# A change to a kernel

A Trainium2 kernel in raw Bass. Each change is traced through the code before it is run; then its result is given, and at the end why.

## The inputs

From the reference program:

~~~python
D_MODEL = 2048
BATCH = 1
SEQ = 256
DEPTH = 1
N_MIXERS = 3
GRID_W = 64
BRANCH_W = D_MODEL
NORM_EPS = 1e-6
POOL_WINDOWS = (2, 4, 8, 16)
N_POOL_GROUPS = 4
POOL_GROUP_DIM = BRANCH_W // N_POOL_GROUPS
GLA_HEADS = 4
GLA_KEY_W = D_MODEL // 2
GLA_VAL_W = BRANCH_W
GLA_DK = GLA_KEY_W // GLA_HEADS
GLA_DV = GLA_VAL_W // GLA_HEADS
GLA_LOWRANK = 16
GLA_TAU = 16.0
GLA_CHUNK = 64
ATTN_HEAD_DIM = 128
ATTN_HEADS = BRANCH_W // ATTN_HEAD_DIM
ATTN_KV_HEADS = 4
ATTN_GROUP = ATTN_HEADS // ATTN_KV_HEADS
ATTN_Q_W = ATTN_HEADS * ATTN_HEAD_DIM
ATTN_KV_W = ATTN_KV_HEADS * ATTN_HEAD_DIM
ATTN_BLOCK = 128
ROPE_AXIS_DIM = ATTN_HEAD_DIM // 2
ROPE_THETA = 10000.0
DEPTH_2 = 2
CHUNK = 64
N_MIXERS_2 = 2
EPS = 1e-6
A_HEADS = 16
A_HEAD_DIM = 128
A_INNER = A_HEADS * A_HEAD_DIM
CONV_K = 4
B_HEADS = 16
B_HEAD_DIM = 128
B_INNER = B_HEADS * B_HEAD_DIM
LEFT_CHUNKS = 8
BAND = (LEFT_CHUNKS + 1) * CHUNK
REL_CLIP = 256
_drawn_inputs = setup_inputs
def setup_inputs(seed=0):
    out = dict(first_inputs(seed))
    for name, value in second_inputs(seed + 1).items():
        if name != "x":
            out[name + "_2"] = value
    return out
def setup_inputs(seed=0):
    import zlib
    import numpy as np
    out = dict(_drawn_inputs(seed))
    spreads = {}
    factors = {'b_mod': 3.402,
     'norm_w_2': 3.201,
     'a_out_norm_w_2': 5.351,
     'b_q_norm_w_2': 8.0,
     'b_k_norm_w_2': 8.0}
    for name, (base, spread) in spreads.items():
        noise = np.random.default_rng([zlib.crc32(name.encode()), seed]).standard_normal(out[name].shape)
        drawn = base * np.exp(spread * noise) if base else spread * noise
        out[name] = __import__('jax').numpy.asarray(drawn.astype(out[name].dtype))
    for name, factor in factors.items():
        out[name] = (out[name] * factor).astype(out[name].dtype)
    return out
~~~

## The kernel

This version passes the check below. Parts that the changes do not touch are left out, as marked.

~~~python
from contextlib import ExitStack
import numpy as np
import concourse.bass as bass
from concourse import mybir
F32 = mybir.dt.float32
F32R = mybir.dt.float32r
ACT = mybir.ActivationFunctionType
ALU = mybir.AluOpType
P = 128
D = 2048
T = 256
KT = D // P
GC = 512
GM = GC // P
SLAB_K = 2
SLABS = KT // SLAB_K
RAW_SLOTS = 4
HL_SLOTS = 8
AHEAD = 15
EPS = 1e-6
HEADS = 16
CHUNK = 64
BATCH = 4
WINDOWS = (2, 4, 8, 16)
PAD = 8
REL = 2 * T + 1
MASKED = -3e38
MOD_SLOTS = 4
U_SLOTS = 8
REACH = T // 2 + PAD
PAIRS = BATCH * (T + P)
GATES = 2 * KT
G_GRP, G_WOUT, G_A, G_AOUT, G_B, G_BOUT, G_END = 0, 4, 8, 24, 28, 44, 48
GRP_SLABS = GM // SLAB_K
HALF_SLABS = SLABS // 2
N_GRP = 4 * SLABS
N_GATE = 14
U_PIECES = 2 * KT
N_WOUT = N_GRP + 4 * GRP_SLABS
N_SLABS = N_WOUT + (G_END - G_WOUT) * SLABS
SLAB_J = 4
HALF = GC // 2
PLAIN = (0, 1, 2, 3, 4, 5, 6, 7)
SPLIT = (0, 1, 2, 4, 5, 6, 3, 7)
U_GRP = 0
U_WOUT = U_GRP + 4
U_A = U_WOUT + 2 * (G_A - G_WOUT)
U_AOUT = U_A + 2 * (G_AOUT - G_A)
U_B = U_AOUT + 2 * (G_B - G_AOUT)
U_BOUT = U_B + 7 * 4
O_H = KT
O_Z = O_H + 4
O_A = O_Z + KT
O_AO = O_A + 4
O_B = O_AO + KT
T_A = O_Z
T_B = T_A + 4
V_BMOD, V_PSC, V_FG, V_NW0, V_NW1, V_CONV = 0, 48, 64, 80, 96, 112
V_ONW, V_QNW, V_KNW, V_ALOG, V_DTB, V_END = 304, 305, 306, 307, 323, 339
C_ID, C_GT, C_ONE, C_UP, C_BD, C_M1, C_M2, C_END = 0, 128, 256, 384, 640, 768, 896, 1024
class Num:
    def __init__(self, c, var=None, mul=0):
        self.c, self.var, self.mul = c, var, mul
    def __add__(self, k):
        return Num(self.c + k, self.var, self.mul)
    def times(self, k):
        return Num(self.c * k, self.var, self.mul * k)
    @property
    def v(self):
        return self.c if self.var is None or self.mul == 0 else self.var * self.mul + self.c
class Own:
    def __init__(self, main):
        self.main, self.count, self.steps, self.loop_of = main, {}, [], None
    def also(self, sem):
        self.count[sem.name] = self.count.get(sem.name, Num(0)) + 1
        return sem
    def up(self, sem):
        self.also(sem)
        self.steps.append((sem, self.count[sem.name]))
        return sem
    def last(self, k=1):
        sem, n = self.steps[-k]
        return sem, n.v
    def reset(self):
        self.steps = [(self.main, self.count[self.main.name])]
    def enter(self, i, per):
        for s, k in per.items():
            self.count[s.name] = Num(self.count.get(s.name, Num(0)).c, i, k)
        self.loop_of = (dict(self.count), per)
        self.reset()
    def leave(self, times):
        was, per = self.loop_of
        rose = {n: self.count[n].c - was.get(n, Num(0)).c for n in self.count}
        told = {s.name: k for s, k in per.items()}
        assert {n: k for n, k in rose.items() if k} == told, (rose, told)
        for n in self.count:
            self.count[n] = Num(was[n].c + was[n].mul * times)
        self.reset()
def unit_of(g):
    if g < G_WOUT:
        return U_GRP + g
    if g < G_B:
        return U_WOUT + 2 * (g - G_WOUT)
    if g >= G_BOUT:
        return U_BOUT + 2 * (g - G_BOUT)
    i, k = divmod(g - G_B, 4)
    return U_B + 7 * i + (0, 2, 4, 5)[k]
def low_of(g, h):
    if g < G_AOUT:
        return 2 * (g - G_A) + h + 1
    i, k = divmod(g - G_B, 4)
    return 2 * (G_AOUT - G_A) + 6 * i + (0, 2, None, 4)[k] + h + 1
def first_half(g):
    return slab_of(Num(g)).c + (7 if g in (G_WOUT, G_A, G_AOUT, G_B, G_BOUT) else 4)
def slab_of(g):
    return g.times(SLABS) + (N_WOUT - G_WOUT * SLABS)
def scale_at(kt):
    return kt if kt < 5 else kt + 4 + (kt > 6)
def shift_at(kt):
    return 5 + kt if kt < 4 else 11 if kt == 4 else 16 + kt
GATE_SLOT = [k % 4 for k in range(28)] + [4, 5, 2, 3]
MOD_SLOT = [i % 4 for i in range(26)] + [4 + i % 2 for i in range(6)]
def gate_behind(n):
    if N_GATE <= n < N_GATE + 27:
        nine, k = divmod(n - N_GATE, 9)
        return 2 + 8 * nine + k if k < 8 else None
    return {9: 0, 11: 1, 47: 26, 48: 27, 49: 28, 50: 29, 52: 30, 53: 31}.get(n)
def mod_use(i):
    return MOD_SLOT[:i].count(MOD_SLOT[i])
def mod_before(i):
    return max(k for k in range(i) if MOD_SLOT[k] == MOD_SLOT[i])
def program(nc, weights, mod_w, x_t, c_d, vecs_d, consts_d, window_d, w_ab_d, bias_d, out_d):
    ctx = ExitStack()
    with ctx:
        top = [nc.sbuf_base + (-nc.sbuf_base) % 64]
        def at(name, shape, dtype, offset=None):
            size = int(np.prod(shape[1:])) * 4
            if offset is None:
                offset = top[0]
                top[0] += size + (-size) % 32
            return nc.alloc_sbuf_tensor_at(name, shape, dtype, offset=offset)
        def sem(name):
            return ctx.enter_context(nc.semaphore(name))
# ... lines 144 to 218 left out
        acc = ctx.enter_context(nc.psum_tensor("acc", [P, 2, 4 * T], F32))
        misc = ctx.enter_context(nc.psum_tensor("misc", [P, 2048], F32))
# ... lines 221 to 224 left out
        def tiles(t, n=4, w=T):
            return t[:, 0:n * w].rearrange("p (k t) -> p k t", k=n)
        def products_of(u):
            by = acc[:, u % 2].rearrange("p (m s t) -> p m s t", m=2, s=2)
            return by[:, :, 0], by[:, :, 1]
        def half_of(t, h):
            return t[:, 2 * T * h:2 * T * (h + 1)].rearrange("p (k t) -> p k t", k=2)
        def half_to(g, h):
            c = g - G_A
            if g >= G_B:
                return half_of((t0, k_s, None, t1)[(g - G_B) % 4], h)
            if c < 8:
                return half_of(t4, h)
            return vo[:, 4 * (c - 8) + 2 * h:4 * (c - 8) + 2 * h + 2] if c < 12 else half_of(gate_z[c - 12], h)
        l_d = [nc.dram_tensor(f"l{k}_d", (P, HEADS * w), F32).ap() for k, w in ((0, T), (1, P))]
        a_d = [nc.dram_tensor(f"a{k}_d", (P, HEADS * w), F32).ap() for k, w in ((0, T), (1, P))]
        bias_x = nc.dram_tensor("bias_x", (P, HEADS * T), F32).ap()
        x_d = nc.dram_tensor("x_d", (P, KT, T), F32).ap()
# ... lines 243 to 257 left out
        s_u = [sem(f"s_u{i}") for i in range(U_SLOTS)]
        s_u_used = [sem("s_u_used0"), sem("s_u_used1")]
        s_hu = sem("s_hu")
        s_u_sum = sem("s_u_sum")
# ... lines 262 to 273 left out
        s_stat = sem("s_stat")
        s_root = sem("s_root")
        s_var2 = sem("s_var2")
        s_x1 = sem("s_x1")
# ... lines 278 to 345 left out
        def _(sp):
            sp.dma_start(c_all[:], c_d.to_broadcast([P, D])).then_inc(s_c, 16)
            sp.dma_start(vecs[:], vecs_d).then_inc(s_vec, 16)
            def mod_block(i):
                if 4 <= i < 26 or i >= 28:
                    sp.wait_ge(s_mod_used, mod_before(i) + 1)
                elif i >= 26:
                    sp.wait_ge(s_pool, 2 if i == 26 else 4)
                slot = MOD_SLOT[i]
                to = mod_ring[:, slot] if slot < MOD_SLOTS else mod_late[:, slot - MOD_SLOTS]
                sp.dma_start(to, mod_w[i]).then_inc(s_mod[slot], 16)
            def u_piece(kt, half):
                slot = 2 * (kt % 4) + half
                if kt >= 4:
                    sp.wait_ge(s_u_used[half], kt - 3)
                row = (2 * kt + half) * P
                sp.dma_start(u_ring[:, slot], weights[row:row + P, :]).then_inc(s_u[slot], 16)
            def land(q, slot):
                sp.dma_start(raw[:, slot], weights[bass.ds((q + U_PIECES).times(P).v, P), :]
                             ).then_inc(s_raw[slot], 16)
            def piece(q):
                if q >= RAW_SLOTS:
                    sp.wait_ge(s_lo, q - RAW_SLOTS + 1)
                land(Num(q), q % RAW_SLOTS)
# ... lines 370 to 396 left out
            def slabs_between(a, b):
                with sp.Fori(a // 4, b // 4) as i:
                    for k in range(4):
                        sp.wait_ge(s_lo, Num(k - 3, i, 4).v)
                        land(Num(k, i, 4), k)
# ... lines 402 to 415 left out
            def x_again(j):
                pool.dma_start(xres[:, 4 * j:4 * j + 4], x_t[:, 4 * j:4 * j + 4]).then_inc(s_x_again[j], 16)
# ... lines 418 to 424 left out
                elif slot in GATE_SLOT[:k]:
                    pool.wait_ge(s_gate, max(m for m in range(k) if GATE_SLOT[m] == slot) + 1)
                else:
                    pool.wait_ge(s_pool, 4)
                row = (U_PIECES + N_SLABS + k) * P
                pool.dma_start(gate_tiles[slot], weights[row:row + P, :]).then_inc(s_gate_in[slot], 16)
                if k == 29:
                    for j in (0, 1):
                        pool.wait_ge(s_gate, 25 + j)
                        x_again(j)
            for j in (2, 3):
                pool.wait_ge(s_gate, 29 + j)
                x_again(j)
            pool.wait_ge(s_opnd, O_Z)
            pool.dma_start(ab_raw[:], w_ab_d.rearrange("p k c -> p (k c)")).then_inc(s_ab, 16)
            up = consts[:, C_UP:C_UP + T]
            up_tile = up[:, 0:P].unsqueeze(1).to_broadcast([P, BATCH, P])
            pool.wait_ge(s_ab_dve, 6)
            def decay_rows(i):
                for h in range(BATCH):
                    for b, w, at_ in ((0, T, h * T), (1, P, BATCH * T + h * P)):
                        col = b * HEADS + BATCH * i + h
                        pool.tensor_scalar(gu_t[:, at_:at_ + w], up[:, 0:w], decay[:, col:col + 1], None, ALU.mult
                                           ).then_inc(s_gu, 1)
            decay_rows(0)
            pool.wait_ge(s_opnd, O_A)
            pool.wait_ge(s_sq, 4 + 20)
            pool.dma_start(x_d, xres[:]).then_inc(s_xd, 16)
            for i in range(4):
                if i:
                    for k in range(2):
                        pool.wait_ge(s_ld[k], 16 * i)
                        pool.wait_ge(s_ad[k], 16 * i)
                pool.wait_ge(s_e, i + 1)
                for view in (dec_t[:, 0:BATCH * T].rearrange("p (h t) -> p h t", h=BATCH)[:, :, 0:P],
                             dec_t[:, BATCH * T:PAIRS].rearrange("p (h t) -> p h t", h=BATCH)):
                    pool.tensor_tensor(view, view, up_tile, ALU.mult).then_inc(s_em, 1)
                if i < 3:
                    pool.wait_ge(s_dm, i + 1)
                    decay_rows(i + 1)
                for tile, done, dst, sems in ((l_t, s_l, l_d, s_ld), (a_t, s_a, a_d, s_ad)):
                    pool.wait_ge(done, i + 1)
                    pool.dma_start(dst[0][:, BATCH * T * i:BATCH * T * (i + 1)], tile[:, 0:BATCH * T]
                                   ).then_inc(sems[0], 16)
                    pool.dma_start(dst[1][:, BATCH * P * i:BATCH * P * (i + 1)], tile[:, BATCH * T:PAIRS]
                                   ).then_inc(sems[1], 16)
            for k in range(2):
                pool.wait_ge(s_ld[k], 64)
            for k in range(2):
                pool.wait_ge(s_ad[k], 64)
            pool.wait_ge(s_xd, 16)
            block_mask = consts[:, C_BD:C_BD + P].rearrange("p (b t) -> p b t", b=4)
            def dense(out, compact, j):
                o = out[:, 0:8 * P].rearrange("p (n b t) -> p n b t", n=8, b=4)
                c = compact[:, 8 * j:8 * j + 8].unsqueeze(2).to_broadcast([P, 8, 4, 32])
                pool.tensor_tensor(o, c, block_mask.unsqueeze(1).to_broadcast([P, 8, 4, 32]), ALU.mult
                                   ).then_inc(s_dense, 1)
            def off_diagonal(col):
                mask = consts[:, col:col + P].unsqueeze(1).to_broadcast([P, BATCH, P])
                for half in range(2):
                    src = (l_x[:, 0:BATCH * T].rearrange("p (h t) -> p h t", h=BATCH)[:, :, 0:P] if half == 0 else
                           l_x[:, BATCH * T:PAIRS].rearrange("p (h t) -> p h t", h=BATCH))
                    out = t2[:, half * BATCH * P:(half + 1) * BATCH * P].rearrange("p (h t) -> p h t", h=BATCH)
                    pool.tensor_tensor(out, src, mask, ALU.mult).then_inc(s_dense, 1)
            for j in range(4):
                for k, (a, b) in enumerate(((0, BATCH * T), (BATCH * T, PAIRS))):
                    if j and k == 0:
                        pool.wait_ge(s_solve_pe, 8 * j - 2)
                    w = b - a
                    pool.dma_start(l_x[:, a:b], l_d[k][:, w * j:w * (j + 1)]).then_inc(s_lx[k], 16)
                for k in range(2):
                    pool.wait_ge(s_lx[k], 16 * (j + 1))
                off_diagonal(C_M1)
                if j == 0:
                    pool.wait_ge(s_inv, 1)
                    dense(t1, xc, 0)
                    pool.wait_ge(s_inv, 2)
                else:
                    pool.wait_ge(s_solve_pe, 8 * j - 1)
                dense(t0, yc, j)
                if j:
                    pool.wait_ge(s_solve_pe, 8 * j)
                for k, (a, b) in enumerate(((0, BATCH * T), (BATCH * T, PAIRS))):
                    w = b - a
                    pool.dma_start(a_x[:, a:b], a_d[k][:, w * j:w * (j + 1)]).then_inc(s_ax[k], 16)
                pool.wait_ge(s_solve_pe, 8 * j + 1)
                off_diagonal(C_M2)
                if j < 3:
                    pool.wait_ge(s_solve_pe, 8 * j + 3)
                    dense(t1, xc, j + 1)
            pool.dma_start(bias_x.rearrange("p (h s) -> h p s", h=HEADS),
                           bass.AP(tensor=bias_d.tensor, offset=bias_d.offset + P, ap=[[REL, HEADS], [-1, P], [1, T]])
                           ).then_inc(s_bx, 16)
            pool.wait_ge(s_solve_pe, 32)
            pool.dma_start(xres[:], x_d).then_inc(s_xb, 16)
            for j in range(4):
                if j:
                    pool.wait_ge(s_biased, j)
                else:
                    pool.wait_ge(s_x1, 5)
                    pool.wait_ge(s_bx, 16)
                pool.dma_start(t4[:], bias_x[:, BATCH * T * j:BATCH * T * (j + 1)]).then_inc(s_bias, 16)
        @block.tensor
        def _(pe):
            def by_channel(out, kt, end, wh, wl, xh, xl):
                for m in range(GM):
                    to = out[:, m * T:(m + 1) * T]
                    ch = slice(m * P, (m + 1) * P)
                    nc.tensor.matmul(to, wh[:, ch], xh, start=kt == 0 and m % 2 == 0, stop=False,
                                     skip_group_check=True)
                    nc.tensor.matmul(to, wh[:, ch], xl, start=False, stop=False, skip_group_check=True)
                    last = nc.tensor.matmul(to, wl[:, ch], xh, start=False, stop=end and m % 2 == 1,
                                            skip_group_check=True)
                return last
            def by_token(out, kt, end, wh, wl, xh, xl):
                for half in range(2):
                    to, t = out[:, half * GC:(half + 1) * GC], slice(half * P, (half + 1) * P)
                    nc.tensor.matmul(to, xh[:, t], wh, start=kt == 0, stop=False)
                    nc.tensor.matmul(to, xh[:, t], wl, start=False, stop=False)
                    last = nc.tensor.matmul(to, xl[:, t], wh, start=False, stop=end)
                return last
            def group(free, n0, par, slot0, hi, lo, kt0=0, slabs=SLABS, ready=None,
                      fillers=None, products=by_channel):
                if free is not None:
                    pe.wait_ge(s_free, free.v)
                for s in range(slabs):
                    slot = (slot0 + s) % HL_SLOTS
                    pe.wait_ge(s_lo, (n0 + (s + 1)).v)
                    for kk in range(SLAB_K):
                        kt = s * SLAB_K + kk
                        if ready and (kt == 0 or ready(kt) != ready(kt - 1)):
                            pe.wait_ge(s_opnd, ready(kt))
                        row = slice(kk * GC, (kk + 1) * GC)
                        last = products(acc[:, par], kt, kt == slabs * SLAB_K - 1, w_hi[:, slot, row],
                                        w_lo[:, slot, row], hi[:, kt0 + kt], lo[:, kt0 + kt])
                    last.then_inc(s_used, 1)
                    if fillers and s in fillers:
                        fillers[s]()
            def joined(g, op, ready=None, fillers=None, order=PLAIN):
                n0, u0 = slab_of(Num(g)).c, unit_of(g)
                for s in range(SLABS):
                    h, part = divmod(order[s], HALF_SLABS)
                    u, slot = u0 + h, (n0 + s) % HL_SLOTS
                    if part == 0:
                        pe.wait_ge(s_free, u - 1)
                    pe.wait_ge(s_lo, n0 + s + 1)
                    for kk in range(SLAB_J):
                        kt = part * SLAB_J + kk
                        if ready and h == 0 and (kt == 0 or ready(kt) != ready(kt - 1)):
                            pe.wait_ge(s_opnd, ready(kt))
                        for m in range(2):
                            to = acc[:, u % 2, m * GC:(m + 1) * GC]
                            ch = slice(kk * HALF + m * P, kk * HALF + (m + 1) * P)
                            nc.tensor.matmul(to, w_hi[:, slot, ch], op[:, kt], start=kt == 0, stop=False,
                                             skip_group_check=True)
                            last = nc.tensor.matmul(to[:, 0:T], w_lo[:, slot, ch], op[:, kt, 0:T], start=False,
                                                    stop=kt == KT - 1, skip_group_check=True)
                    last.then_inc(s_used, 1)
                    if fillers and s in fillers:
                        fillers[s]()
            def partition_sums(src, out, first=True, last=True):
                for k in range(4):
                    ins = nc.tensor.matmul(out, ones, src[:, k * T:(k + 1) * T],
                                           start=first and k == 0, stop=last and k == 3)
                if last:
                    ins.then_inc(s_stat, 1)
            def bank(b):
                return acc[:, b // 2, b % 2 * GC:(b % 2 + 1) * GC] if b < 4 else misc[:, (b - 4) * GC:(b - 3) * GC]
            def pair_of_banks(j):
                return acc[:, j] if j < 2 else misc[:, (j - 2) * 2 * GC:(j - 1) * 2 * GC]
            def u_part(kt, j):
                for half in range(2):
                    last = nc.tensor.matmul(bank(2 * j + half), vo[:, kt, half * P:(half + 1) * P],
                                            u_ring[:, 2 * (kt % 4) + j // 2, j % 2 * GC:(j % 2 + 1) * GC],
                                            start=kt == 0, stop=kt == KT - 1, skip_group_check=True)
                return last
            def u_ready(kt, half):
                pe.wait_ge(s_u[2 * (kt % 4) + half], 16 * (kt // 4 + 1))
            def u_first(kt):
                pe.wait_ge(s_hu, kt + 1)
                u_ready(kt, 0)
                u_part(kt, 0)
                u_part(kt, 1).then_inc(s_u_used[0], 1)
            def row_sums():
                pe.wait_ge(s_con, 16)
                pe.wait_ge(s_sums, 1)
                for half in range(2):
                    for k in range(4):
                        at_ = 2 * GC + T + half
                        nc.tensor.matmul(misc[:, at_:at_ + 1], t0[:, k * T + half * P:k * T + (half + 1) * P],
                                         ones[:, 0:1], start=k == 0, stop=k == 3)
                partition_sums(t0, misc[:, 2 * GC:2 * GC + T])
            def pool_windows(j):
                if j == 0:
                    pe.wait_ge(s_window, 16)
                pe.wait_ge(s_utok, j + 1)
                out = pair_of_banks(j)
                for m in range(GM):
                    ch = slice(m * P, (m + 1) * P)
                    nc.tensor.matmul(out[:, m * T:m * T + REACH], u_tok[:, j, 0, ch], window[:, j, 0],
                                     start=m % 2 == 0, stop=False, skip_group_check=True)
                    last = nc.tensor.matmul(out[:, (m + 1) * T - REACH:(m + 1) * T], u_tok[:, j, 1, ch],
                                            window[:, j, 1], start=False, stop=m % 2 == 1, skip_group_check=True)
                last.then_inc(s_pool, 1)
            for kt in range(4):
                u_first(kt)
                u_ready(kt, 1)
                u_part(kt, 2)
            row_sums()
            u_first(4)
            pe.wait_ge(s_root, 1)
            for kt in range(4):
                u_part(kt, 3).then_inc(s_u_used[1], 1)
            u_ready(4, 1)
            u_part(4, 2)
            u_part(4, 3).then_inc(s_u_used[1], 1)
            for kt in range(5, KT - 2):
                u_first(kt)
                u_ready(kt, 1)
                u_part(kt, 2)
                u_part(kt, 3).then_inc(s_u_used[1], 1)
            pe.wait_ge(s_hu, KT)
            for j in range(4):
                if j == 3:
                    pool_windows(0)
                for kt in (KT - 2, KT - 1):
                    if j % 2 == 0:
                        u_ready(kt, j // 2)
                    last = u_part(kt, j)
                    if j % 2 and kt == KT - 2:
                        last.then_inc(s_u_used[j // 2], 1)
                last.then_inc(s_u_sum, 1)
            for j in range(1, 4):
                pool_windows(j)
            def g_half(part, j):
                if part == 0:
                    pe.wait_ge(s_pooled, j + 1)
                for s in range(HALF_SLABS):
                    n = (part * 4 + j) * HALF_SLABS + s
                    slot = n % HL_SLOTS
                    pe.wait_ge(s_lo, n + 1)
                    for kk in range(SLAB_K):
                        kt = part * KT // 2 + s * SLAB_K + kk
                        if j == 0:
                            pe.wait_ge(s_opnd, kt + 1)
                        row = slice(kk * GC, (kk + 1) * GC)
                        last = by_channel(pair_of_banks(j), kt, kt == KT - 1, w_hi[:, slot, row], w_lo[:, slot, row],
                                          a_hi[:, kt], a_lo[:, kt])
                    last.then_inc(s_used, 1)
            for part in range(2):
                for j in range(4):
                    g_half(part, j)
            for j in range(4):
                if j < 2:
                    pe.wait_ge(s_silu_g, j + 1)
                group(Num(G_GRP + j - 1) if j > 1 else None, Num(N_GRP + j * GRP_SLABS), j % 2, j * GRP_SLABS,
                      b_hi, b_lo, kt0=4 * j, slabs=GRP_SLABS)
            def early_sums():
                pe.wait_ge(s_sums, 4)
                partition_sums(t3, misc[:, 0:T], last=False)
                pe.wait_ge(s_sums, 5)
                partition_sums(t4, misc[:, 512:512 + T], last=False)
            for j in range(4):
                joined(G_WOUT + j, a_op, ready=None if j else lambda kt: O_H + kt // 4 + 1,
                       fillers={6: early_sums} if j == 3 else None, order=PLAIN if j else SPLIT)
            def last_sums():
                pe.wait_ge(s_sq, 4 + 16)
                partition_sums(t0, misc[:, 0:T], first=False)
                pe.wait_ge(s_sq, 4 + 20)
                partition_sums(t1, misc[:, 512:512 + T], first=False)
            def operand_b(kt):
                return O_Z + kt + 1
            def pairs(lhs, rhs, done, also=None):
                for h in range(BATCH):
                    k = h * T
                    nc.tensor.matmul(misc[:, k:k + T], lhs(h, 0), rhs(h, 0, T), start=True, stop=also is None)
                    if also:
                        nc.tensor.matmul(misc[:, k + P:k + T], also, rhs(h, 1, P), start=False, stop=True)
                    k = BATCH * T + h * P
                    last = nc.tensor.matmul(misc[:, k:k + P], lhs(h, 1), rhs(h, 1, P), start=True, stop=True)
                last.then_inc(done, 1)
            def head_sums(n, src, at_=0):
                pe.wait_ge(s_sq2, n.v)
                for h in range(BATCH):
                    last = nc.tensor.matmul(misc[:, at_ + h * T:at_ + (h + 1) * T], ones, src[:, h * T:(h + 1) * T],
                                            start=True, stop=True)
                last.then_inc(s_nrm, 1)
            def split_sums(n):
                pe.wait_ge(s_ones, 1)
                pe.wait_ge(s_sql, n.v)
                for h in range(BATCH):
                    out, of = misc[:, h * T:(h + 1) * T], slice(h * T, (h + 1) * T)
                    nc.tensor.matmul(out, ones_r[:], sq_hi[:, of], start=True, stop=False)
                    last = nc.tensor.matmul(out, ones_r[:], sq_lo[:, of], start=False, stop=True)
                last.then_inc(s_nrm, 1)
            def query_sums(i):
                if i:
                    pe.wait_ge(s_a, i)
                head_sums(Num(2 * i + 1), t2)
            def log_decays(i):
                pe.wait_ge(s_rinv, 2 * i + 1)
                pe.wait_ge(s_gu, 8 * i + 8)
                later = consts[:, C_GT:C_GT + P]
                def rhs(h, half, w):
                    k = h * T if half == 0 else BATCH * T + h * P
                    return gu_t[:, k:k + w]
                pairs(lambda h, half: later, rhs, s_dm, also=ones)
            def key_products(i, q, done):
                def rhs(h, half, w):
                    return q[:, h * T + half * P:h * T + half * P + w]
                pairs(lambda h, half: k_n[:, h * T + half * P:h * T + half * P + P], rhs, done)
            def key_key(i):
                pe.wait_ge(s_qkn, 2 * i + 2)
                key_products(i, k_n, s_kk)
            def key_query(i):
                pe.wait_ge(s_l, i + 1)
                key_products(i, q_n, s_qk)
            def decay_and_beta():
                pe.wait_ge(s_ab_lo, 1)
                pe.wait_ge(s_opnd, operand_b(KT - 1))
                for kt in range(KT):
                    wh, wl = (w[:, kt * 2 * HEADS:(kt + 1) * 2 * HEADS] for w in (ab_hi, ab_lo))
                    out = misc[0:2 * HEADS, 1536:1536 + T]
                    nc.tensor.matmul(out, wh, b_hi[:, kt], start=kt == 0, stop=False)
                    nc.tensor.matmul(out, wh, b_lo[:, kt], start=False, stop=False)
                    last = nc.tensor.matmul(out, wl, b_hi[:, kt], start=False, stop=kt == KT - 1)
                last.then_inc(s_ab_mm, 1)
            joined(G_A, b_op, ready=operand_b, fillers={4: last_sums, 6: decay_and_beta}, order=SPLIT)
            def decay_and_beta_by_token():
                pe.wait_ge(s_ab_dve, 1)
                for half in range(2):
                    at_ = 1536 + half * 2 * HEADS
                    last = nc.tensor.transpose(misc[:, at_:at_ + 2 * HEADS],
                                               ab_c[0:2 * HEADS, half * P:(half + 1) * P],
                                               ident[0:2 * HEADS, 0:2 * HEADS])
                last.then_inc(s_ab_mm, 1)
            for i in range(4):
                g = G_A + 1 + 2 * i
                fill = {5: lambda: query_sums(i), 7: lambda: log_decays(i)}
                if i == 0:
                    fill[0] = decay_and_beta_by_token
                else:
                    fill[2] = lambda: key_query(i - 1)
                joined(g, b_op, fillers=fill)
                joined(g + 1, b_op, fillers={
                    3: lambda: head_sums(Num(2 * i + 2), t2), 6: lambda: key_key(i)})
            for k in range(9, 12):
                joined(G_A + k, b_op, fillers={2: lambda: key_query(3)} if k == 9 else None)
            def tile_of(t, half, h):
                k = (half * BATCH + h) * P
                return t[:, k:k + P]
            def eight(bank, lhs, rhs):
                for half in range(2):
                    for h in range(BATCH):
                        k = 1024 * bank + (half * BATCH + h) * P
                        last = nc.tensor.matmul(misc[:, k:k + P], tile_of(lhs, half, h), tile_of(rhs, half, h),
                                                start=True, stop=True)
                return last
            def value(j, h, half):
                return vo[:, BATCH * j + h, half * P:(half + 1) * P]
            def solve(j, step):
                done = None
                if step == 0:
                    pe.wait_ge(s_dense, 6 * j + 3)
                    if j:
                        pe.wait_ge(s_solve_act, 6 * j)
                    done = eight(0, t2, t1)
                elif step == 1:
                    pe.wait_ge(s_solve_act, 6 * j + 1)
                    pe.wait_ge(s_dense, 6 * j + 4)
                    eight(1, t3, t0)
                    done = eight(0, t0, t3)
                elif step == 2:
                    pe.wait_ge(s_solve_dve, 3 * j + 1)
                    pe.wait_ge(s_dense, 6 * j + 6)
                    pe.wait_ge(s_vt, j + 1)
                    eight(0, t2, t1)
                    for h in range(BATCH):
                        for half in range(2):
                            k = 1024 + h * T + half * P
                            done = nc.tensor.transpose(misc[:, k:k + P], value(j, h, half), ident)
                elif step == 3:
                    pe.wait_ge(s_solve_act, 6 * j + 3)
                    done = eight(1, t3, t0)
                elif step == 4:
                    pe.wait_ge(s_solve_dve, 3 * j + 2)
# ... lines 811 to 840 left out
            def early_sums_b():
                pe.wait_ge(s_sums, 7)
                partition_sums(t3, misc[:, 0:T], last=False)
# ... lines 844 to 847 left out
            def last_sums_b():
                pe.wait_ge(s_sq, 24 + 4)
                partition_sums(t0, misc[:, 0:T], first=False)
            def root_by_token():
                pe.wait_ge(s_root, 4)
                for half in range(2):
                    last = nc.tensor.matmul(misc[:, 512 + half:513 + half], r1[:, half * P:(half + 1) * P],
                                            ident[:, 0:1], start=True, stop=True)
                last.then_inc(s_rt, 1)
            def turn(c, i, mul):
                return Num(c + i * mul)
            def scores(i):
                pe.wait_ge(s_bn, turn(2, i, 2).v)
                for h in range(BATCH):
                    k = h * T
                    nc.tensor.matmul(misc[:, k:k + T], t2[:, k + P:k + T], t0[:, k:k + T], start=True, stop=True)
                    at_ = BATCH * T + h * P
                    last = nc.tensor.matmul(misc[:, at_:at_ + P], t2[:, k:k + P], t0[:, k:k + P],
                                            start=True, stop=True)
                last.then_inc(s_score, 1)
            def transposed(i):
                pe.wait_ge(s_pn, turn(1, i, 1).v)
                for h in range(BATCH):
                    k, at_ = h * T, BATCH * T + h * P
                    nc.tensor.transpose(misc[:, k:k + P], p_t[:, at_:at_ + P], ident)
                    nc.tensor.transpose(misc[:, k + P:k + T], p_t[:, k:k + P], ident)
                    last = nc.tensor.transpose(misc[:, at_:at_ + P], p_t[:, k + P:k + T], ident)
                last.then_inc(s_pt, 1)
# ... lines 876 to 886 left out
            def key_value_gate(i):
                g = G_B + 4 * i + 1
                joined(g, b_op, fillers={3: lambda: split_sums(turn(1, i, 2))})
                u = unit_of(g + 1)
                group(Num(u - 1), slab_of(Num(g + 1)), u % 2, 0, b_hi, b_lo, products=by_token, fillers={
                    3: lambda: split_sums(turn(2, i, 2)), 6: lambda: scores(i)})
                joined(g + 2, b_op, fillers={4: lambda: transposed(i), 6: lambda: attended(i)})
# ... lines 894 to 902 left out
        def wide(t, k0=0):
            return t[:, k0:k0 + 4].rearrange("p k t -> p (k t)")
        def halves_of_pairs():
            return (1, 0, T), (0, BATCH * T, P)
        @block.scalar
        def _(act):
# ... lines 909 to 921 left out
            def round_tiles(out, src, ready, bias=None):
                act.wait_ge(s_tmp, ready)
                if bias is None:
                    ins = nc.scalar.activation(out, src, ACT.Copy)
                else:
                    ins = nc.scalar.activation(out, src, ACT.Identity, bias=bias)
                ins.then_inc(own.up(s_rnd), 1)
            def round_scaled(out, src, scale):
                nc.scalar.activation(out, src, ACT.Copy, scale=scale).then_inc(own.up(s_rnd), 1)
            def rsqrt(out, src, done, scale=1.0, power=0.0):
                nc.scalar.activation(out, src, ACT.Ln, bias=eps, scale=scale).then_inc(own.up(s_act), 1)
                act.wait_ge(*own.last())
                nc.scalar.activation(out, out, ACT.Exp, bias=power, scale=-0.5).then_inc(own.up(done), 1)
            def low_half(g, h):
                act.wait_ge(s_used, slab_of(Num(g + 1)).c if h else first_half(g))
                nc.scalar.activation(half_to(g, h), products_of(unit_of(g) + h)[1], ACT.Copy
                                     ).then_inc(own.up(s_low), 1)
            def modulated(kt):
                act.wait_ge(s_mod_used, scale_at(kt) + 1)
                if kt % 4 == 0:
                    act.wait_ge(s_x[kt // 4], 16)
                nc.scalar.activation(vo[:, kt], xres[:, kt], ACT.Copy, scale=modv[:, KT + kt:KT + kt + 1]
                                     ).then_inc(own.up(s_hu), 1)
            def squares(j):
                act.wait_ge(s_x[j], 16)
                if j == 3:
                    act.wait_ge(s_dve, 2)
                nc.scalar.activation((t0, t1, t2, t1)[j][:, 0:4 * T], wide(xres, 4 * j), ACT.Square
                                     ).then_inc(own.up(s_sq), 1)
            def operand_a(kt):
                round_tiles(a_hi[:, kt], tiles(t2)[:, kt % 4], kt + 1, bias=modv[:, kt:kt + 1])
            def u_by_token(j):
                act.wait_ge(s_u_sum, j + 1)
                for half in range(2):
                    src = acc[:, j] if j < 2 else misc[:, (j - 2) * 2 * GC:(j - 1) * 2 * GC]
                    nc.scalar.activation(u_tok[:, j, half], src[:, half * GC:(half + 1) * GC], ACT.Copy,
                                         scale=roots[:, T + half:T + half + 1]
                                         ).then_inc(own.up(s_utok if half else s_act), 1)
            def pooled_hi(j):
                act.wait_ge(s_pool, j + 1)
                if j == 0:
                    act.wait_ge(s_mod_used, shift_at(10))
                src = acc[:, j] if j < 2 else misc[:, (j - 2) * 2 * GC:(j - 1) * 2 * GC]
                nc.scalar.activation(b_hi[:, 4 * j:4 * j + 4], tiles(src), ACT.Copy).then_inc(own.up(s_pool_hi), 1)
            def gate_g(j):
                act.wait_ge(s_used, 4 * HALF_SLABS + HALF_SLABS * (j + 1))
                src = acc[:, j] if j < 2 else misc[:, (j - 2) * 2 * GC:(j - 1) * 2 * GC]
                nc.scalar.activation(wide(vo, 4 * j), src, ACT.Silu).then_inc(own.up(s_silu_g), 1)
# ... lines 970 to 976 left out
            act.wait_ge(s_stat, 1)
            rsqrt(roots[:], misc[:, 2 * GC:2 * GC + T + 2], s_root, scale=1.0 / D)
            modulated(5)
            operand_a(0)
# ... lines 981 to 1014 left out
            for j in range(4):
# ... lines 1016 to 1032 left out
                if j == 3:
                    hi_parts(n, 4)
                    act.wait_ge(s_stat, 2)
                    rsqrt(r1, misc[:, 0:T], s_root, scale=1.0 / D)
                    act.wait_ge(s_var2, 1)
                    rsqrt(r2[:], r2[:], s_root, scale=1.0 / D)
                    hi_parts(n + 4, 3)
                    low_half(G_A, 0)
# ... lines 1041 to 1063 left out
            def norm_inputs(c):
                act.wait_ge(s_taps, c + 1)
                if c:
                    act.wait_ge(s_qkn, c)
                nc.scalar.activation(t1[:, 0:4 * T], t0[:, 0:4 * T], ACT.Silu).then_inc(own.up(s_act), 1)
                act.wait_ge(*own.last())
                nc.scalar.activation(t2[:, 0:4 * T], t1[:, 0:4 * T], ACT.Square).then_inc(own.up(s_sq2), 1)
            def roots_of_sums(c, power):
                act.wait_ge(s_nrm, c + 1)
                rsqrt(t3[:], misc[:, 0:1024], s_rinv, power=power)
            def packed_blocks(i):
                act.wait_ge(s_l, i + 1)
                for half, k0, w in ((0, 0, T), (1, BATCH * T, P)):
                    for b in range(4):
                        q = slice(32 * b, 32 * b + 32)
                        of = l_t[q, k0:k0 + BATCH * w].rearrange("p (h t) -> p h t", h=BATCH)[:, :, q]
                        at_ = 8 * i + 4 * half
                        nc.scalar.activation(l_c[q, at_:at_ + 4], of, ACT.Copy).then_inc(own.up(s_lc), 1)
# ... lines 1082 to 1114 left out
            def first_tap_v(v):
                act.wait_ge(s_scaled, 9 + v)
                act.wait_ge(*own.last())
                for m in range(GM):
                    col = V_CONV + 16 * (8 + v) + 4 * m + 3
                    nc.scalar.activation(tiles(taps_v)[:, m], vo[:, 4 * v + m], ACT.Copy, scale=vecs[:, col:col + 1]
                                         ).then_inc(own.up(s_tap), 1)
            def silu_v(v):
                act.wait_ge(s_taps, 9 + v)
                nc.scalar.activation(wide(vo, 4 * v), taps_v[:], ACT.Silu).then_inc(own.up(s_vt), 1)
# ... lines 1125 to 1178 left out
            for j in range(4):
# ... lines 1180 to 1188 left out
                if j == 3:
                    hi_parts(n, 3)
                    act.wait_ge(s_stat, 4)
                    rsqrt(r1, misc[:, 0:T], s_root, scale=1.0 / D)
                    hi_parts(n + 3, 3)
                    act.wait_ge(s_rt, 1)
# ... lines 1195 to 1259 left out
        def _(dve):
            own = Own(s_lo)
            def summed(tile, weight, col, start, out, done):
                nc.vector.tensor_tensor_reduce(out=tile, in0=tile, in1=weight, scale=1.0, scalar=start,
                                               op0=ALU.mult, op1=ALU.add, accum_out=out
                                               ).then_inc(own.up(done), 1)
# ... lines 1266 to 1275 left out
            def lo_parts(n, count):
                for k in range(count):
# ... lines 1278 to 1282 left out
                    if m.var is None and m.c < HL_SLOTS:
                        if m.c < HL_SLOTS - 2:
                            dve.wait_ge(s_u_used[m.c % 2], KT - 3 + m.c // 2)
                        else:
                            dve.wait_ge(s_u_sum, 2 if m.c % 2 == 0 else 4)
# ... lines 1288 to 1293 left out
            def lo_tiles(out_lo, src, hi, rounded, bias=None):
                dve.wait_ge(s_rnd, rounded)
                if bias is None:
                    ins = nc.vector.tensor_tensor(out_lo, src, hi.bitcast(F32), ALU.subtract)
                else:
                    ins = nc.vector.scalar_tensor_tensor(out=out_lo, in0=src, scalar=bias, in1=hi.bitcast(F32),
                                                         op0=ALU.add, op1=ALU.subtract)
                ins.then_inc(own.up(s_opnd), 1)
            def lo_scaled(kt, scales, col, rounded):
                dve.wait_ge(s_rnd, rounded)
                nc.vector.scalar_tensor_tensor(out=b_lo[:, kt], in0=xres[:, kt], scalar=scales[:, col + kt:col + kt + 1],
                                               in1=b_hi[:, kt].bitcast(F32), op0=ALU.mult, op1=ALU.subtract
                                               ).then_inc(own.up(s_opnd), 1)
            def add(out, in0, in1, op=ALU.add, done=None):
                nc.vector.tensor_tensor(out, in0, in1, op).then_inc(own.up(done or s_dve), 1)
            def scaled(out, src, scalar, row, done=None):
                nc.vector.scalar_tensor_tensor(out=out, in0=src, scalar=scalar, in1=row,
                                                       op0=ALU.mult, op1=ALU.mult
                                                           ).then_inc(own.up(done or s_dve), 1)
            def evicted_half(g, h, root, done=None):
                out = half_to(g, h)
                dve.wait_ge(*own.last())
                dve.wait_ge(s_low, low_of(g, h))
                nc.vector.tensor_tensor(out, products_of(unit_of(g) + h)[0], out, ALU.add).then_inc(own.up(s_free), 1)
                dve.wait_ge(*own.last())
                nc.vector.tensor_tensor(out, out, root.unsqueeze(1).to_broadcast([P, 2, T]), ALU.mult
                                        ).then_inc(own.up(done or s_dve), 1)
            def half_done(g, h):
                dve.wait_ge(*own.last())
                dve.wait_ge(s_used, slab_of(Num(g + 1)).c if h else first_half(g))
            def mod_column(i, col):
                slot = MOD_SLOT[i]
                dve.wait_ge(s_mod[slot], 16 * (mod_use(i) + 1))
                tile = mod_ring[:, slot] if slot < MOD_SLOTS else mod_late[:, slot - MOD_SLOTS]
                summed(tile, silu_b[:], col, vecs[:, V_BMOD + col:V_BMOD + col + 1], modv[:, col:col + 1], s_mod_used)
            def scale_column(kt):
                mod_column(scale_at(kt), KT + kt)
            def shift_column(kt):
                mod_column(shift_at(kt), kt)
            def normed(kt):
                if kt == 0:
                    dve.wait_ge(s_root, 1)
                if kt >= 4:
                    dve.wait_ge(s_opnd, kt - 3)
                scaled(tiles(t2)[:, kt % 4], xres[:, kt], modv[:, KT + kt:KT + kt + 1], r1, s_tmp)
            def operand_a(kt):
                dve.wait_ge(s_mod_used, shift_at(kt) + 1)
                lo_tiles(a_lo[:, kt], tiles(t2)[:, kt % 4], a_hi[:, kt], kt + 1, bias=modv[:, kt:kt + 1])
            def pooled_lo(j):
                dve.wait_ge(s_pool_hi, j + 1)
                src = acc[:, j] if j < 2 else misc[:, (j - 2) * 2 * GC:(j - 1) * 2 * GC]
                nc.vector.tensor_tensor(b_lo[:, 4 * j:4 * j + 4], tiles(src), b_hi[:, 4 * j:4 * j + 4].bitcast(F32),
                                        ALU.subtract).then_inc(own.up(s_pooled), 1)
            def add_squares(j):
                dve.wait_ge(s_sq, j + 1)
                if j > 1:
                    dve.wait_ge(*own.last())
                add(t0[:, 0:4 * T], t0[:, 0:4 * T], (t0, t1, t2, t1)[j][:, 0:4 * T], done=s_sums if j == 3 else None)
# ... lines 1352 to 1440 left out
            for j in range(4):
# ... lines 1442 to 1450 left out
                if j == 3:
                    lo_parts(n, 4)
                    dve.wait_ge(s_root, 2)
                    dve.wait_ge(s_stat, 3)
                    add(r2[:], misc[:, 512:512 + T], r1, ALU.mult)
                    dve.wait_ge(*own.last())
                    add(r2[:], r2[:], r1, ALU.mult, done=s_var2)
                    dve.wait_ge(s_root, 3)
                    add(r2[:], r2[:], r1, ALU.mult)
                    dve.wait_ge(*own.last())
# ... lines 1461 to 1474 left out
            ab = misc[:, 1536:1600].rearrange("p (a h) -> p a h", a=2)
            halves = [ab_t[:, k].rearrange("p (a h) -> p a h", a=2) for k in range(5)]
            def steps_begun():
                dve.wait_ge(s_ab_mm, 2)
                dtb = vecs[:, V_DTB:V_DTB + HEADS].unsqueeze(1).to_broadcast([P, 2, HEADS])
                add(halves[0], ab[:, :, 0:HEADS], dtb, done=s_ab_dve)
                dve.wait_ge(*own.last())
                nc.vector.tensor_scalar(ab_t[:, 1], ab_t[:, 0], -1.0, None, ALU.mult).then_inc(own.up(s_ab_dve), 1)
                dve.wait_ge(*own.last())
                add(ab_t[:, 1], ab_t[:, 0], ab_t[:, 1], ALU.min, done=s_ab_dve)
            def steps_ended():
# ... lines 1486 to 1493 left out
                nc.vector.scalar_tensor_tensor(
                    out=decay[:].rearrange("p (a h) -> p a h", a=2), in0=halves[0], scalar=-1.0,
                    in1=ab_t[:, 4, 0:HEADS].unsqueeze(1).to_broadcast([P, 2, HEADS]), op0=ALU.mult, op1=ALU.mult
                        ).then_inc(own.up(s_ab_dve), 1)
# ... lines 1498 to 1509 left out
            def pair_products(i, out, done):
                for h in range(BATCH):
                    for half, k, w in ((0, h * T, T), (1, BATCH * T + h * P, P)):
                        last = (h, half) == (BATCH - 1, 1)
                        col = half * HEADS + BATCH * i + h
                        scaled(out[:, k:k + w], misc[:, k:k + w], beta[:, col:col + 1], dec_t[:, k:k + w],
                               done=done if last else None)
            def evicted(c, h):
                of_k = s_scaled_k if c in (1, 3, 5, 7) else None
                evicted_half(G_A + c, h, r2[:], (s_scaled if c < 12 else s_zr) if h else of_k)
            def normed_heads(c, out):
                dve.wait_ge(s_rinv, c + 1)
                add(out[:], t1[:, 0:4 * T], t3[:], ALU.mult, done=s_qkn)
            def query_products(i):
                dve.wait_ge(s_qk, i + 1)
                pair_products(i, a_t, s_a)
            def identity_blocks():
                dve.wait_ge(*own.last())
                nc.vector.memset(inv[:], 0.0).then_inc(own.up(s_dve), 1)
                dve.wait_ge(*own.last())
                flat = inv[:].rearrange("p a b -> p (a b)")
                nc.vector.memset(flat[:, 0:1024:33], 1.0).then_inc(own.up(s_dve), 1)
# ... lines 1532 to 1563 left out
            def invert(s):
                below = 31 - s
                tmp = prod[:, 0:below * (s + 1)].rearrange("p (t c) -> p t c", t=below)
                row = inv[:, s, 0:s + 1].unsqueeze(1).to_broadcast([P, below, s + 1])
                col = blk[:, s, s + 1:32].unsqueeze(2).to_broadcast([P, below, s + 1])
                dve.wait_ge(*own.last())
                add(tmp, col, row, ALU.mult)
                dve.wait_ge(*own.last())
                add(inv[:, s + 1:32, 0:s + 1], inv[:, s + 1:32, 0:s + 1], tmp, ALU.subtract)
# ... lines 1573 to 1585 left out
            def start_of_inverses():
                dve.wait_ge(s_lc, 32)
                nc.vector.transpose(blk[:].rearrange("p s t -> p t s"), l_c[:].rearrange("p n t -> p t n")
                                    ).then_inc(own.up(s_dve), 1)
# ... lines 1590 to 1598 left out
            def residual(j):
                for kt in range(4 * j, 4 * j + 4):
                    scaled(xres[:, kt], xres[:, kt], vecs[:, V_FG + kt:V_FG + kt + 1], r1, done=s_res)
# ... lines 1602 to 1610 left out
            V_TAPS = {(G_A + 11, 0): (0, range(GM))}
# ... lines 1612 to 1614 left out
            ROWS = {G_A + 8: (0, 1, 2, 3, 4, 5, 6, 8, 10), G_A + 9: (10, 12, 14, 16, 18, 20, 22, 24, 25),
# ... lines 1616 to 1653 left out
            for j in range(4):
# ... lines 1655 to 1666 left out
                else:
                    lo_parts(n, 7)
                    dve.wait_ge(s_root, 4)
                    evicted_half(G_B, 0, r1)
                    lo_parts(n + 7, 1)
            def by_head(t, k, w):
                return t[:, k:k + BATCH * w].rearrange("p (h s) -> p h s", h=BATCH)
# ... lines 1674 to 1757 left out
def slabs(m, groups):
    k = m.shape[0]
    cols = np.stack([m[:, c:c + GC] for c in groups])
    s = cols.reshape(len(groups), k // (SLAB_K * P), SLAB_K, P, GC).transpose(0, 1, 3, 2, 4)
    return s.reshape(-1, P, SLAB_K * GC)
def joined_slabs(m, c, order=PLAIN):
    s = m[:, c:c + GC].reshape(HALF_SLABS, SLAB_J, P, 2, HALF).transpose(3, 0, 2, 1, 4)
    return s.reshape(SLABS, P, SLAB_J * HALF)[list(order)]
def joined_stage(m, columns):
    return np.concatenate([joined_slabs(m, c, PLAIN if k else SPLIT) for k, c in enumerate(columns)])
def channels(v):
    return v.reshape(-1, P).T
# ... lines 1770 to 1789 left out
def build_mod(i):
    blocks = i["w_mod"][0][:, :2 * D].T.reshape(2, KT, P, D)
    order = sorted([(scale_at(k), 1, k) for k in range(KT)] + [(shift_at(k), 0, k) for k in range(KT)])
    return np.stack([blocks[which, k] for _, which, k in order])
def build_window():
    w = np.zeros((4, T, T), np.float32)
    for j, width in enumerate(WINDOWS):
        for t in range(T):
            a, b = max(t - width // 2, 0), min(t + width // 2, T)
            w[j, a:b, t] = 1.0 / (b - a)
            w[j, t, t] -= 1.0
    return np.stack([w[:, :P, :REACH], w[:, P:, T - REACH:]], axis=1).transpose(2, 0, 1, 3)
def build_vecs(i, order_a):
    conv = i["a_conv_w_2"][0]
    conv = np.stack([conv[:, c + P * m:c + P * (m + 1)] for c in order_a[:12] for m in range(GM)])
    rows = [i["a_a_log_2"][0], i["a_dt_bias_2"][0]]
    return np.concatenate([
        channels(i["b_mod"][0]), channels(i["pool_scale"][0]), channels(i["final_norm_g"]),
        channels(i["norm_w_2"][0]), channels(i["norm_w_2"][1]), conv.transpose(2, 0, 1).reshape(P, -1),
        i["a_out_norm_w_2"].T, i["b_q_norm_w_2"].T, i["b_k_norm_w_2"].T,
        *[np.broadcast_to(r, (P, r.size)) for r in rows]], axis=1)
def build_consts():
    r, c = np.arange(P)[:, None], np.arange(P)[None, :]
    one = np.ones((P, P))
    half, quarter = c // 64 == r // 64, c // 32 == r // 32
    return np.concatenate([r == c, r > c, one, r <= c, one, quarter, half & ~quarter, ~half],
                          axis=1).astype(np.float32)
def kernel(**inputs):
# ... lines 1818 to 1835 left out
    args = [nc.dram_tensor(k, v.shape, F32, kind="ExternalInput").ap() for k, v in arrays.items()]
    out = nc.dram_tensor("out", (P, KT, T), F32, kind="ExternalOutput").ap()
# ... lines 1838 to 1841 left out
~~~

## The check

Each version is built for the chip and then run in the instruction-level simulator with its race detector on. The run must end, and the outputs must be finite and agree with the reference within bounds. A version can fail by a data race, a semaphore race, a deadlock, NaN or inf, wrong values, a read of memory that it has not written, or a refusal by the build. The simulator fills memory that was never written with NaN and refuses most reads of bytes that still belong to an earlier tile. The race detector takes semaphore waits and drains, with what follows from them, as order. Queue order serves between TensorE's matmuls and transposes, except in the row-tile case below; on another engine it does not order a compute instruction's write after an earlier compute instruction's read, whatever the distance. It also counts as data races, when nothing orders them, two engines on one PSUM bank and 32-partition quadrant, reads included; two matmuls from different row tiles of one tiling mode into one bank and quadrant; and two Pool instructions in which different Q7 cores both read or both write the same 16 partitions, the cores being counted from each operand's start partition. A wait on an engine's compute instruction covers its earlier compute instructions. Most reads of SBUF or PSUM bytes last written under another tensor's name are refused, padding included.

## Change 1, to the kernel above

~~~diff
--- before.py
+++ after.py
@@ -592,8 +592,8 @@
                 return acc[:, b // 2, b % 2 * GC:(b % 2 + 1) * GC] if b < 4 else misc[:, (b - 4) * GC:(b - 3) * GC]
             def pair_of_banks(j):
                 return acc[:, j] if j < 2 else misc[:, (j - 2) * 2 * GC:(j - 1) * 2 * GC]
-            def u_part(kt, j):
-                for half in range(2):
+            def u_part(kt, j, halves=(0, 1)):
+                for half in halves:
                     last = nc.tensor.matmul(bank(2 * j + half), vo[:, kt, half * P:(half + 1) * P],
                                             u_ring[:, 2 * (kt % 4) + j // 2, j % 2 * GC:(j % 2 + 1) * GC],
                                             start=kt == 0, stop=kt == KT - 1, skip_group_check=True)
@@ -630,11 +630,12 @@
                 u_first(kt)
                 u_ready(kt, 1)
                 u_part(kt, 2)
+                u_part(kt, 3, (1,))
             row_sums()
             u_first(4)
             pe.wait_ge(s_root, 1)
             for kt in range(4):
-                u_part(kt, 3).then_inc(s_u_used[1], 1)
+                u_part(kt, 3, (0,)).then_inc(s_u_used[1], 1)
             u_ready(4, 1)
             u_part(4, 2)
             u_part(4, 3).then_inc(s_u_used[1], 1)
~~~

### Trace

1. Inventory of the diff.
   - Hunk 1: `u_part` gains `halves=(0, 1)`, and its loop runs over `halves`. It touches the PSUM bank `bank(2 * j + half)`, the `vo` columns and the `u_ring` slot.
   - Hunk 2a: in the `kt` 0..3 loop, `u_part(kt, 3, (1,))` is added after `u_part(kt, 2)`, before `row_sums()`, with no increment.
   - Hunk 2b: after `pe.wait_ge(s_root, 1)`, the four calls become `u_part(kt, 3, (0,)).then_inc(s_u_used[1], 1)`.

2. Banks. For j=3, `bank(6)` is `misc[:, 1024:1536]` and `bank(7)` is `misc[:, 1536:2048]`. Each is 512 fp32, one 2 KiB bank. The early calls write only bank 7; the late calls write only bank 6.

3. Does `row_sums` share a bank with the early products? Its column sums go to `at_ = 2 * GC + T + half`, that is 1280 and 1281. Its `partition_sums` goes to `misc[:, 1024:1280]`. All of that is bank 6. The Trainium skill's PSUM page says `first_mm` clears only the bank holding the output, so these starts leave bank 7's bits alone. Bank 7 keeps its partial sums.

4. Does ScalarE collide with the early matmuls? `rsqrt(roots[:], misc[:, 2 * GC:2 * GC + T + 2], s_root, ...)` reads 1024..1281, bank 6, after `s_stat` 1. While it reads, PE may run `u_first(4)`, which writes banks 0..3 in `acc`. Bank 7 was written earlier and is a different bank anyway. Bank 6 is next written after `pe.wait_ge(s_root, 1)`, as before; that increment sits on the Exp, which follows a wait on the Ln that read PSUM.

5. Accumulation in bank 7, by hand:
   - kt=0: `start=kt == 0` true, early, half 1. Bits are cleared and data overwritten.
   - kt=1, 2, 3: early, start false, accumulate.
   - kt=4: full `u_part(4, 3)` adds to both halves.
   - kt=15: `stop` true.

   In bank 6, kt=0 half 0 starts after the root wait and discards the statistics, which have been read by then. kt=1..3 add, then 4..15. Each (kt, half) product appears exactly once: (0..3, 1) early, (0..3, 0) late, and both from kt=4 on. The order of kt within each bank is unchanged, so the sums are unchanged too.

6. Operands of the early calls. Half 1 reads `vo[:, kt, 128:256]`; `u_first(kt)` holds `pe.wait_ge(s_hu, kt + 1)`, and `modulated` writes the whole `vo[:, kt]`. The moving operand is `u_ring[:, 2 * (kt % 4) + 1, 512:1024]`. For kt=0 that is slot 1, for kt=3 slot 7. `u_ready(kt, 1)` precedes with `s_u[slot]` >= 16, and the piece's DMA fills the whole slot. Both are written before the read.

7. Could slot 2*(kt%4)+1 be refilled too soon, now that its readers are divided? The refill for kt=4 waits `s_u_used[1]` >= 1. That count comes from `u_part(0, 3, (0,))`, the last reader of slot 1. The half-1 read and the j=2 reads precede it on PE, and MATMULs complete in program order by the Trainium skill's TensorE page. For kt=7 the wait is 4, met by `u_part(3, 3, (0,))`, the last reader of slot 7.

8. Semaphore totals. `s_u_used[1]` still rises four times in the late loop, once at kt=4, then per kt as before. The early calls add nothing. The waits in `lo_parts` with thresholds `KT - 3 + m.c // 2` see the same counts; the rest of that function is partly left out, but its printed thresholds are met by the same kt.

9. Is a wait cycle possible? The new matmuls carry no new wait and need only what the loop already awaited. `u_ready(4, 1)` needs `s_u_used[1]` >= 1, still posted earlier in program order. `s_root` needs `row_sums`, which needs `s_sums` 1 from squares of x; nothing in that printed chain waits on the late half.

10. Does another engine touch bank 7 in this interval? Printed uses of columns from 1536 up include `decay_and_beta` and its readers, `pooled_hi` and `pooled_lo`, `gate_g`, `u_by_token(3)` behind `s_u_sum` 4, and later phases. All come later. Some early ScalarE and VectorE lines are left out, so they cannot be inspected; PE's early stream is printed whole and puts nothing in bank 7 for them to read.

11. Python and legality. `halves` is a tuple in every call, so `last` is always bound. Output width is 512 fp32 in one bank, with unchanged operand types. `skip_group_check=True` stays on these calls. The unskipped `row_sums` groups live in bank 6, with no group open there at that time, since the bank-6 product group opens later.

12. Weighing. Splitting j=3 by half matches the bank boundary exactly, and only bank 6 was ever reserved for the statistics. The riskiest new access is the early write to `misc[:, 1536:2048]` beside the statistics; `return acc[...] if b < 4 else misc[:, (b - 4) * GC:(b - 3) * GC]` puts it in its own bank. The forecast is that the version passes.

Verdict before the run: it passes the check (chance of passing: 96 in 100).

### Result

The version passed the check.

## Why change 1 passed

A near version deadlocked:

~~~text
DeadlockException: Deadlock detected!
simulate(): machine quiescent with 44 timeline(s) still parked — deadlock:
  core 0 I-10703: parked on SemWait { wait: SyncWait { sync_type: semaphore, id: 115, ant_name: Some("s_mod2"), wait_mode: sem_ge_imm, wait_value: Some(48), wait_reg: None }, receive_overhead_ns: 7 }
  core 0 I-148: parked on SemWait { wait: SyncWait { sync_type: semaphore, id: 140, ant_name: Some("s_u_used1"), wait_mode: sem_ge_imm, wait_value: Some(1), wait_reg: None }, receive_overhead_ns: 0 }
[cut]
~~~

From that version to this one:

~~~diff
--- before.py
+++ after.py
@@ -634,10 +634,10 @@
             row_sums()
             u_first(4)
+            pe.wait_ge(s_root, 1)
+            for kt in range(4):
+                u_part(kt, 3, (0,)).then_inc(s_u_used[1], 1)
             u_ready(4, 1)
             u_part(4, 2)
-            u_part(4, 3, (1,))
-            pe.wait_ge(s_root, 1)
-            for kt in range(5):
-                u_part(kt, 3, (0,)).then_inc(s_u_used[1], 1)
+            u_part(4, 3).then_inc(s_u_used[1], 1)
             for kt in range(5, KT - 2):
                 u_first(kt)
~~~

The place easiest to break is the refill of `u_ring` for `kt` 4. `u_ready(4, 1)` makes PE wait for `s_u[1]` at 32. The second 16 comes from `u_piece(4, 1)`, which SP issues only after `sp.wait_ge(s_u_used[half], kt - 3)`, that is `s_u_used[1]` at 1. In this version `u_part(kt, 3, (0,)).then_inc(s_u_used[1], 1)` runs four times before `u_ready(4, 1)`, so the count is already coming.

The near version placed `u_ready(4, 1)` before every increment of `s_u_used[1]`. PE waited for the piece, and SP waited for PE. The message shows an instruction parked on `s_u_used1` with `wait_value: Some(1)`, which is that wait. The one on `s_mod2` at 48 is likely a Vector `mod_column` whose block sits behind the parked SP queue. The deciding rule, that a wait blocks what follows it on its queue, shows in the code and the message.

The other risk is PSUM. The early products go to `misc[:, 1536:2048]`, while the statistics and the `roots` read stay in `misc[:, 1024:1282]`, another bank. By the PSUM page, `first_mm` clears only the bank it writes, so these partial sums survive `row_sums()`.

The trace in hindsight. The forecast was right. Step 9 decided the risk that the near run exposes: `u_ready(4, 1)` needs `s_u_used[1]` at 1, "still posted earlier in program order". Step 7 gave the SP side of it, with thresholds 1 for `kt` 4 and 4 for `kt` 7, both of which recount correctly. Steps 2 to 5 closed the bank question with the correct columns. Step 12 named the bank as the riskiest access; the refill order was at least as delicate, as the near run shows. Steps 8, 9 and 10 touched left-out lines: part of `lo_parts`, SP's issue order, and early Scalar and Vector work. The pass settles those doubts for the simulator; a chip run was not run.

To carry over. When matmuls that release a ring slot are moved or split, check that the first release still stands on PE's queue ahead of the wait for that slot's refill, and that matmuls of a group still accumulating, moved ahead of another group's start, write a different PSUM bank or quadrant.
